# A change to a kernel

A Trainium2 kernel in raw Bass. Each change is traced through the code before it is run; then its result is given, and at the end why.

## The inputs

From the reference program:

~~~python
D_MODEL = 1024
BATCH = 1
SEQ = 256
DEPTH = 2
HEAD_DIM = 64
MIX_WIDTH = D_MODEL
DIFF_WIDTH = MIX_WIDTH // 2
MOBA_WIDTH = MIX_WIDTH - DIFF_WIDTH
DIFF_HEADS = DIFF_WIDTH // (2 * HEAD_DIM)
DIFF_V_DIM = 2 * HEAD_DIM
MOBA_HEADS = MOBA_WIDTH // HEAD_DIM
PROJ_WIDTH = 3 * DIFF_WIDTH + 3 * MOBA_WIDTH
N_BIAS_HEADS = DIFF_HEADS + MOBA_HEADS
D_FF = ((8 * D_MODEL // 3 + 127) // 128) * 128
CONV_WIDTH = 3
DIFF_Q_BLOCK = 128
MOBA_BLOCK = 256
MOBA_TOPK = 3
MOBA_Q_CHUNK = 64
REL_BUCKETS = 32
REL_MAX_EXACT = REL_BUCKETS // 2
REL_MAX_DISTANCE = 1024
NORM_EPS = 1e-6
N_HEADS = 8
HEAD_DIM_2 = 128
D_ATTN = N_HEADS * HEAD_DIM_2
Q_BLOCK = 128
FORGET_BIAS = 2.0
D_RNN = D_MODEL
N_RNN_BLOCKS = 16
RNN_BLOCK = D_RNN // N_RNN_BLOCKS
CONV_WIDTH_2 = 4
LRU_C = 8.0
D_FF_2 = 2816
N_IN = 3 * D_ATTN + N_HEADS + 2 * D_RNN + 2 * D_MODEL
_drawn_inputs = setup_inputs
def setup_inputs(seed=0):
    out = dict(first_inputs(seed))
    for name, value in second_inputs(seed + 1).items():
        if name != "x":
            out[name + "_2"] = value
    return out
def setup_inputs(seed=0):
    import zlib
    import numpy as np
    out = dict(_drawn_inputs(seed))
    spreads = {}
    factors = {'ln_attn_g': 3.287,
     'qk_norm_g': 4.87,
     'diff_subln_g': 5.6,
     'ln_ffn_g': 4.079,
     'conv_b': 3.971,
     'ffn1_norm_2': 5.185,
     'mix_norm_2': 4.953,
     'q_norm_2': 8.0,
     'k_norm_2': 8.0,
     'conv_b_2': 3.241,
     'lru_b_a_2': 8.0,
     'lru_b_x_2': 8.0,
     'ffn2_norm_2': 5.849}
    for name, (base, spread) in spreads.items():
        noise = np.random.default_rng([zlib.crc32(name.encode()), seed]).standard_normal(out[name].shape)
        drawn = base * np.exp(spread * noise) if base else spread * noise
        out[name] = __import__('jax').numpy.asarray(drawn.astype(out[name].dtype))
    for name, factor in factors.items():
        out[name] = (out[name] * factor).astype(out[name].dtype)
    return out
~~~

## The kernel

This version passes the check below. Parts that the changes do not touch are left out, as marked.

~~~python
import math
from contextlib import ExitStack
import concourse.bass as bass
from concourse import mybir
F32 = mybir.dt.float32
F32R = mybir.dt.float32r
BF16 = mybir.dt.bfloat16
ALU = mybir.AluOpType
ACT = mybir.ActivationFunctionType
AX_X = mybir.AxisListType.X
P = 128
LAYERS = 2
SEQ = 256
TB = SEQ // P
D = 1024
KT = D // P
# ... lines 17 to 19 left out
CW = 512
STEPS = 6
# ... lines 22 to 27 left out
BIAS_HEADS = 12
HD1 = 64
HD2 = 128
# ... lines 31 to 35 left out
U_FFN, U_WIN, U_WOUT, U_MIX = 33, 12, 4, 40
# ... lines 37 to 45 left out
K_ID, K_TRI, K_ONEU, K_MASK, K_N = 0, 128, 256, 512, 768
# ... lines 47 to 54 left out
        self.eng, self.sem, self.n = eng, sem, 0
    def link(self, ins):
        self.n += 1
        ins.then_inc(self.sem, 1)
        return self.n
    def wait(self, n=None):
        self.eng.wait_ge(self.sem, self.n if n is None else n)
# ... lines 62 to 66 left out
def build_program(nc, a, out):
    with ExitStack() as ctx:
        def sb(name, shape, dt=F32):
            return ctx.enter_context(nc.sbuf_tensor(name, shape, dt))
        def sem(name):
            return ctx.enter_context(nc.semaphore(name))
# ... lines 73 to 77 left out
        y_hi, y_lo = sb("y_hi", [P, KT, SEQ], F32R), sb("y_lo", [P, KT, SEQ], F32R)
# ... lines 79 to 81 left out
        tmp = sb("tmp", [P, 3072])
        t4 = sb("t4", [P, 1024])
# ... lines 84 to 92 left out
        eps = sb("eps", [P, 1])
        neglam = sb("neglam", [P, LAYERS])
        ss = sb("ss", [P, TB])
        std = sb("std", [P, TB])
        rstd = sb("rstd", [P, TB])
        gss = sb("gss", [P, 16])
        gstd = sb("gstd", [P, 16])
        grstd = sb("grstd", [P, 16])
        warm = sb("warm", [1, 4])
# ... lines 102 to 107 stand in the diff
        ident, tri = cst[:, K_ID:K_ID + P], cst[:, K_TRI:K_TRI + P]
        one_u = cst[:, K_ONEU:K_ONEU + 256]
        mask = cst[:, K_MASK:K_MASK + 256]
        bias = big[:, 0:3 * D].rearrange("p (h k) -> p h k", h=BIAS_HEADS)
# ... lines 112 to 122 left out
        def staged(n):
            return stage[:, 1024 * (n % 2):1024 * (n % 2 + 1)].rearrange("p (t c) -> p t c", t=TB)
        sq = t4[:, :].rearrange("p (t c) -> p t c", t=TB)
# ... lines 126 to 129 left out
        xr_t = v_flat.rearrange("p (t s) -> p t s", t=KT)
# ... lines 131 to 137 stand in the diff
        part_sum = stage[:, :].rearrange("p (t c) -> p t c", t=TB)
        sig = big[:, 2 * D:3 * D].rearrange("p (t c) -> p t c", t=TB)
        prow = tmp[:, 0:1024].rearrange("p (n l c) -> p n l c", n=4, l=LAYERS)
# ... lines 141 to 145 left out
        by_key = nc.dram_tensor("by_key", (LAYERS, H2, 384), F32, kind="Internal").ap()
        bank = [ctx.enter_context(nc.psum_tensor(f"bank{i}", [P, 512], F32)) for i in range(8)]
        A, B, C, E = 0, 2, 4, 6
        raw_full = [sem(f"raw_full{s}") for s in range(NS)]
        hi_ready, lo_ready, part_done = sem("hi_ready"), sem("lo_ready"), sem("part_done")
        half_done = sem("half_done")
        x_ready, turned_x, rh_hi, rh_ready = sem("x_ready"), sem("turned_x"), sem("rh_hi"), sem("rh_ready")
        ss_ready, rstd_ready = sem("ss_ready"), sem("rstd_ready")
        silu_ready, prod_ready, turned_g = sem("silu_ready"), sem("prod_ready"), sem("turned_g")
        g_hi_ready, g_ready = sem("g_hi_ready"), sem("g_ready")
# ... lines 156 to 171 stand in the diff
            sem("f_done"), sem("f_staged"), sem("f_turned"), sem("f_abs"), sem("f_exp"), sem("f_ready"), sem("f_summed"), sem("f_copied"),
            sem("decay_ready"))
        st_by_key, ld_decay = sem("st_by_key"), [sem(f"ld_decay{n}") for n in range(3)]
        gate_in, sig_ready, part_ready, merged_ready, turned_m, m_hi, m_ready = (
            sem("gate_in"), sem("sig_ready"), sem("part_ready"), sem("merged_ready"), sem("turned_m"), sem("m_hi"),
            sem("m_ready"))
        side_loaded, gates_loaded, lin_cleared = sem("side_loaded"), sem("gates_loaded"), sem("lin_cleared")
# ... lines 179 to 203 left out
        def pair_at(where, p):
            block, layer = where
            return 8 * layer + p if block == 1 else 8 * LAYERS + 4 * layer + p
# ... lines 207 to 218 left out
            return ((block, layer + 1) if layer + 1 < LAYERS or block == 2 else (2, 0)), 0
# ... lines 220 to 225 stand in the diff
            return bank[x_banks(where, n)[k % 4]][:, SEQ * (k // 4):SEQ * (k // 4) + SEQ]
        def acc(t, c):
            return bank[C + 2 * c + t]
# ... lines 229 to 232 left out
        def _(sp):
            sp.dma_start(ident, a["const_main"][:, K_ID:K_ID + P]).then_inc(ld_ident, 16)
# ... lines 235 to 375 left out
        def _(pe):
            def three(out_, lh, ll, rh, rl, start, stop):
                pe.matmul(out_, lh, rh, start=start, stop=False, skip_group_check=True)
                pe.matmul(out_, lh, rl, start=False, stop=False, skip_group_check=True)
# ... lines 380 to 386 stand in the diff
                    if ready is not None and t == 0:
                        pe.wait_ge(rh_ready, ready + k + 1)
# ... lines 389 to 397 left out
                    mm.then_inc(part_done, 1)
# ... lines 399 to 404 stand in the diff
                    for kk in range(4):
                        mm = tile(1, kk)
# ... lines 407 to 630 left out
            def turn_staged(n, ready, at, banks):
                pe.wait_ge(ready, at)
                src = staged(n)
                for b in range(2):
                    for i in range(2):
                        for t in range(TB):
                            c = (2 * b + i) * P
                            mm = pe.transpose(bank[banks + b][:, i * SEQ + t * P:i * SEQ + (t + 1) * P],
                                              src[:, t, c:c + P], ident)
                    mm.then_inc(turned_q, 1)
            def scores(where, p):
# ... lines 642 to 651 left out
                for m in range(2):
# ... lines 653 to 659 left out
                    pe.matmul(s[:, 0:256], qk[r, qt, 128:256], qk[r, kt, 0:256], start=True, stop=True,
                              skip_group_check=True)
                    mm = pe.matmul(s[:, 256:384], qk[r, qt, 0:128], qk[r, kt, 0:128], start=True, stop=True,
                                   skip_group_check=True)
# ... lines 664 to 681 stand in the diff
                pe.wait_ge(pt_ready, pair_at(where, 3) + 1)
                for t in range(TB):
                    for p in range(4):
                        o = bank[A + t][:, p * P:(p + 1) * P]
                        pr = probs_d[:, p, :]
                        if t == 0:
                            mm = pe.matmul(o, pr[:, 0:128], v[:, 0, p * P:(p + 1) * P], start=(p == 0), stop=True,
                                           skip_group_check=True)
                        else:
                            pe.matmul(o, pr[:, 128:256], v[:, 0, p * P:(p + 1) * P], start=(p == 0), stop=False,
                                      skip_group_check=True)
                            mm = pe.matmul(o, pr[:, 256:384], v[:, 1, p * P:(p + 1) * P], start=False, stop=True,
# ... lines 694 to 700 stand in the diff
                        for t in range(TB):
                            c = (2 * b + i) * P
                            mm = pe.transpose(bank[A + b][:, i * SEQ + t * P:i * SEQ + (t + 1) * P],
                                              src[:, t, c:c + P], ident)
# ... lines 705 to 731 stand in the diff
                            pe.wait_ge(qk_ready, q0 + 2 * (c - 2) + t + 1)
                    u = u0 + (c + 2 * (n // 2) if l == 0 and c < 2 else 2 * c + n // 2)
                    quarter(u, n // 2, n % 2, (A, B)[c % 2], r_hi, r_lo,
                            KT * norm_at(where, 0) if c == 0 else None, stored)
                def out_part(n, i):
# ... lines 737 to 745 stand in the diff
                def warm(n):
# ... lines 747 to 826 left out
                part(5, 1)
# ... lines 828 to 852 stand in the diff
                turn_x(where, 1, 0)
# ... lines 854 to 858 left out
            for l in range(LAYERS):
# ... lines 860 to 900 left out
                def turned(n):
                    if n:
                        pe.wait_ge(qk_ready, 8 * LAYERS + 16 * l + 2 * n)
# ... lines 904 to 910 stand in the diff
# ... lines 911 to 1069 left out
        def _(act):
            own = Chain(act, act_own)
            A_ = nc.scalar.activation
            def hi(u, h):
                n = 2 * u + h
                if u < UNITS:
                    if n == 0:
                        act.wait_ge(ld_first, 16)
                    else:
                        act.wait_ge(raw_full[u % NS], landed(u))
                    if n >= NH:
                        act.wait_ge(part_done, n + 1 - NH)
                    A_(w_hi[:, n % NH, :], raw[:, u % NS, HALF * h:HALF * (h + 1)], ACT.Copy).then_inc(hi_ready, 1)
# ... lines 1083 to 1294 left out
            def group_std(count, hd, at):
# ... lines 1296 to 1326 stand in the diff
            loads = [(dst, src, ld_par[kind]) for kind, dst, src in param_loads(a, prow) if kind < 2]
            act.dma_start(loads[0][0], loads[0][1]).then_inc(ld_gain, 16)
            for dst, src, done in loads[1:]:
                act.dma_start(dst, src).then_inc(done, 16)
# ... lines 1331 to 1333 left out
            for l in range(LAYERS):
# ... lines 1335 to 1345 left out
                def lambda_exps():
                    if l == 0:
                        act.wait_ge(lam_sum, 1)
                        A_(lgs[:, 7, 4:8], lgs[:, 7, 0:4], ACT.Exp).then_inc(lam_exp, 1)
                def rnn_logs():
                    if l == 0:
                        act.wait_ge(lam_in, 1)
# ... lines 1353 to 1382 stand in the diff
                       ).then_inc(dn_hi, 1)
# ... lines 1384 to 1406 left out
                hi(u0 + 2, 1)
# ... lines 1408 to 1427 stand in the diff
                hi(u0 + 6, 1)
                rnn_logs()
# ... lines 1430 to 1440 stand in the diff
                hi(u0 + 8, 1)
                store(2, 1)
# ... lines 1443 to 1451 stand in the diff
                hi(u0 + 10, 1)
# ... lines 1453 to 1459 left out
                hi(u0 + 12, 1)
# ... lines 1461 to 1486 stand in the diff
                hi(u0 + 15, 1)
# ... lines 1488 to 1493 left out
            for l in range(LAYERS):
# ... lines 1495 to 1527 left out
                def stage_chunk(n, t):
                    if n == 0:
                        act.wait_ge(rstd_ready, norm_at(where, 1) + 1)
                    if n >= 2 and t == 0:
                        act.wait_ge(turned_q, q0 + 2 * (n - 2) + 2)
                    chunk_wait(u + 2 * n + 1, h + n, t)
                    A_(staged(n)[:, t, :], bank[(A, B)[n % 2] + t][:, :], ACT.Identity, scale=rstd[:, t:t + 1]
                       ).then_inc(rnn_staged, 1)
                def store(n, b):
# ... lines 1537 to 1545 left out
                    for i in range(2):
                        tile = 4 * (n // 2) + 2 * b + i
                        cb = C2_BREST + (KT if n % 2 else 0) + tile
                        last = A_((gr_t if n % 2 else xr_t)[:, tile, :], bank[E + b][:, i * SEQ:(i + 1) * SEQ],
                                  ACT.Gelu_apprx_tanh if n % 2 else ACT.Identity, bias=par2[:, l, cb:cb + 1])
                    last.then_inc(qk_ready, 1)
                def squares_of(n):
# ... lines 1553 to 1559 stand in the diff
                    act.wait_ge(f_done, l + 1)
                    if l:
                        act.wait_ge(st_by_key, 16 * l)
                    A_(sums_f[:, 0:256], bank[C][0:H2, 0:256], ACT.Copy).then_inc(f_staged, 1)
# ... lines 1564 to 1744 left out
        def _(dve):
            own = Chain(dve, dve_own)
            V = nc.vector
            def lo_part(dst, src, hi):
                return V.tensor_tensor(dst, src, hi.bitcast(F32), ALU.subtract)
            def lo(u, h):
                n = 2 * u + h
                if u < UNITS:
                    dve.wait_ge(hi_ready, n + 1)
                    lo_part(w_lo[:, n % NH, :], raw[:, u % NS, HALF * h:HALF * (h + 1)], w_hi[:, n % NH, :]
                            ).then_inc(lo_ready, 1)
# ... lines 1756 to 1777 left out
            def add(src, c, t, scale):
                for a0, n in (((0, 256), (256, 256)) if c == 0 else ((CW, CW),)):
                    V.scalar_tensor_tensor(out=x[:, t, a0:a0 + n], in0=src[:, a0 - CW * c:a0 - CW * c + n], scalar=scale,
                                           in1=x[:, t, a0:a0 + n], op0=ALU.mult, op1=ALU.add
                                           ).then_inc(x_ready, n // 256)
# ... lines 1783 to 1878 left out
            def ffn_conv(where, n, f, u0, h0):
# ... lines 1880 to 2020 left out
# ... lines 2021 to 2027 stand in the diff
                dve.wait_ge(gstd_ready, at + 1)
                own.link(V.reciprocal(grstd[:, 0:count], gstd[:, 0:count]))
                own.wait()
                src = stage[:, 1024 * (n % 2):1024 * (n % 2 + 1)].rearrange("p (g d) -> p g d", d=hd)
                V.tensor_tensor(src, src, grstd[:, 0:count].unsqueeze(2).broadcast_to([P, count, hd]), ALU.mult
                                ).then_inc(done, 1)
            def logits(where, p):
# ... lines 2035 to 2046 left out
                for m in range(2):
# ... lines 2048 to 2052 left out
                    for c, ps, ad in ((0, slice(0, 256), add_), (1, slice(256, 384), low)):
                        n = 2 * m + c
                        last = V.tensor_tensor_reduce(out=probs[:, e, m, ps], in0=bank[C + m][:, ps], in1=ad,
                                                      scale=-1.0, scalar=3e38, op0=ALU.add, op1=ALU.min,
                                                      accum_out=nmax[:, e, n:n + 1])
                last.then_inc(logits_ready, 1)
            def normalise(where, p):
                dve.wait_ge(exp_ready, pair_at(where, p) + 1)
# ... lines 2061 to 2088 stand in the diff
                last.then_inc(att_out, 1)
# ... lines 2090 to 2113 left out
            V.memset(lin_x, 0.0).then_inc(lin_cleared, 1)
# ... lines 2115 to 2120 stand in the diff
                def copy_gains():
                    if l == 0:
                        dve.wait_ge(gain_turned, 1)
                        src = bank[E + 1][:, 0:2 * P].rearrange("p (l c) -> p l c", l=LAYERS)
                        V.tensor_copy(par1[:, :, 0:KT], src[:, :, 0:KT]).then_inc(gain_ready, 1)
# ... lines 2126 to 2190 left out
                def rnn_rest():
                    if l == 0:
# ... lines 2193 to 2196 left out
                        own.link(V.tensor_scalar(par2[:, :, C2_POS:C2_POS + KT], c5, -1.0, None, ALU.mult))
                        own.wait()
# ... lines 2199 to 2209 stand in the diff
                    V.tensor_scalar(v[:, t, off:off + CW], bank[(A, B)[c % 2] + t][:, :], rstd[:, t:t + 1], None,
                                    ALU.mult).then_inc(v_ready, 1)
                def dn_low(b):
                    dve.wait_ge(dn_hi, 2 * l + b + 1)
                    V.scalar_tensor_tensor(out=y_lo[:, 2 * b:2 * b + 2, :], in0=two(A + b),
                                           scalar=par1[:, l, C1_SUB:C1_SUB + 1],
                                           in1=y_hi[:, 2 * b:2 * b + 2, :].bitcast(F32), op0=ALU.mult,
                                           op1=ALU.subtract).then_inc(dn_out, 1)
                def add_out(c, t):
                    chunk_wait(u0 + U_WIN + 2 + c, h0 + 6 + c, t)
                    add(bank[(A, B)[c] + t], c, t, 1.0)
                def low_first(k):
                    if l == 0:
                        norm_lo(where, 0, k)
                copy_gains()
# ... lines 2225 to 2264 left out
                lo(u0 + 7, 1)
# ... lines 2266 to 2272 stand in the diff
                lo(u0 + 9, 1)
                logits(where, 1)
                sums(3)
# ... lines 2276 to 2287 stand in the diff
                lo(u0 + 12, 0)
# ... lines 2289 to 2313 stand in the diff
                lo(u0 + 16, 0)
# ... lines 2315 to 2373 left out
                def stage_chunk(n, t):
                    if t == 0:
                        dve.wait_ge(turned_q, q0 + 2 * (n - 2) + 2)
                        dve.wait_ge(side_loaded, 80 * l + 80)
                    chunk_wait(u + 2 * n + 1, h + n, t)
                    V.scalar_tensor_tensor(out=staged(n)[:, t, :], in0=bank[(A, B)[n % 2] + t][:, :],
                                           scalar=rstd[:, t:t + 1], in1=bqkv[:, CW * (n - 4):CW * (n - 3)],
                                           op0=ALU.mult, op1=ALU.add).then_inc(staged_ready, 1)
# ... lines 2382 to 2385 left out
                def copy_v(c, t):
                    chunk_wait(u + 17 + 2 * c, h + 8 + c, t)
                    V.scalar_tensor_tensor(out=v[:, t, CW * c:CW * (c + 1)], in0=bank[(A, B)[c] + t][:, :],
                                           scalar=rstd[:, t:t + 1], in1=bqkv[:, 2 * D + CW * c:2 * D + CW * (c + 1)],
                                           op0=ALU.mult, op1=ALU.add).then_inc(v_ready, 1)
# ... lines 2391 to 2658 left out
~~~

## The check

Each version is built for the chip and then run in the instruction-level simulator with its race detector on. The run must end, and the outputs must be finite and agree with the reference within bounds. A version can fail by a data race, a semaphore race, a deadlock, NaN or inf, wrong values, a read of memory that it has not written, or a refusal by the build. The simulator fills memory that was never written with NaN and refuses most reads of bytes that still belong to an earlier tile.

## Change 1, to the kernel above

~~~diff
--- before.py
+++ after.py
@@ -102,6 +102,9 @@
         nmax = sb("nmax", [P, 2, 4])
         esum = sb("esum", [P, 2, 4])
         esc = sb("esc", [P, 2, 4])
+        hsum = sb("hsum", [P, 8, 4])
+        hrec = sb("hrec", [P, 8, 4])
+        rsq = sb("rsq", [P, TB, 4])
         lgs = sb("lgs", [P, 8, 16])
         lf = sb("lf", [P, TB * H2])
         sums_f = sb("sums_f", [H2, 384])
@@ -131,7 +134,7 @@
         gr_t = qk[:, 8:16, :]
         probs = tmp[:, 0:1536].rearrange("p (e m k) -> p e m k", e=2, m=2)
         probs_d = tmp[:, 1536:3072].rearrange("p (n k) -> p n k", n=4)
-        probs_t = tmp[:, 1536:2304].rearrange("p (m k) -> p m k", m=2)
+        probs_t = [tmp[:, 1536 + 768 * n:2304 + 768 * n].rearrange("p (m k) -> p m k", m=2) for n in range(2)]
         decay = [d.rearrange("p (m k) -> p m k", m=2) for d in (
             big[:, 3 * D:3 * D + 768], big[:, 3 * D + 768:3 * D + 1536], t4[:, 0:768], tmp[:, 2304:3072])]
         decay01 = big[:, 3 * D:3 * D + 1536].rearrange("p (h k) -> p h k", h=4)
@@ -156,16 +159,17 @@
         spread, factors_ready, scaled = sem("spread"), sem("factors_ready"), sem("scaled")
         conv_main, conv_done, csilu_ready, cprod_ready = (
             sem("conv_main"), sem("conv_done"), sem("csilu_ready"), sem("cprod_ready"))
+        log_ready = sem("log_ready")
         staged_ready, sq_ready, gss_ready, gstd_ready, qn_ready, turned_q, qk_ready = (
             sem("staged_ready"), sem("sq_ready"), sem("gss_ready"), sem("gstd_ready"), sem("qn_ready"),
             sem("turned_q"), sem("qk_ready"))
-        v_ready, q_staged, rnn_staged = sem("v_ready"), sem("q_staged"), sem("rnn_staged")
+        v_ready, rnn_staged = sem("v_ready"), sem("rnn_staged")
         scored, logits_ready, exp_ready, probs_ready, turned_p, pt_ready, pv_done = (
             sem("scored"), sem("logits_ready"), sem("exp_ready"), sem("probs_ready"), sem("turned_p"),
             sem("pt_ready"), sem("pv_done"))
-        att_hi, att_out = sem("att_hi"), sem("att_out")
-        pv_diff, ds_ready, dn_ready, turned_d, dn_hi, dn_out = (
-            sem("pv_diff"), sem("ds_ready"), sem("dn_ready"), sem("turned_d"), sem("dn_hi"), sem("dn_out"))
+        att_hi, att_out, ym_ready, turned_y = sem("att_hi"), sem("att_out"), sem("ym_ready"), sem("turned_y")
+        pv_diff, dn_ready, turned_d, dn_hi, dn_out = (
+            sem("pv_diff"), sem("dn_ready"), sem("turned_d"), sem("dn_hi"), sem("dn_out"))
         lru_conv, lru_lin, lru_gates, lru_m, lru_sqrt, lru_y, lru_hi, lru_done = (
             sem(f"lru_{n}") for n in ("conv", "lin", "gates", "m", "sqrt", "y", "hi", "done"))
         f_done, f_staged, f_turned, f_abs, f_exp, f_ready, f_summed, f_copied, decay_ready = (
@@ -220,6 +224,10 @@
         def att_at(where, p):
             block, layer = where
             return 4 * layer + p - 4 if block == 1 else 4 * LAYERS + 4 * layer + p
+        def probs_at(where, p):
+            return 4 * where[1] + p if where[0] == 1 else 4 * LAYERS + 4 * where[1] + p
+        def side(p, t):
+            return bank[(C, E)[p % 2] + t][:, 384:512]
         def x_banks(where, n):
             return (C, C + 1, E, E + 1) if (where[0] == 1 and n == 1) or where == (1, 0) and n == 0 else (B, B + 1, C, C + 1)
         def x_tile(where, n, k):
@@ -380,7 +388,7 @@
                 return pe.matmul(out_, ll, rh, start=False, stop=stop, skip_group_check=True)
             def nothing():
                 pass
-            def quarter(u, half, n, banks, oh, ol, ready=None, free=None):
+            def quarter(u, half, n, banks, oh, ol, ready=None, free=None, each=None):
                 def tile(t, kk):
                     k = 4 * half + kk
                     s, c = (2 * u + kk // 2) % NH, CW * (kk % 2)
@@ -399,6 +407,8 @@
                 elif n == 0:
                     pe.wait_ge(lo_ready, 2 * u + 2)
                     for kk in range(4):
+                        if each is not None:
+                            each(kk)
                         mm = tile(0, kk)
                     mm.then_inc(half_done, 1)
                 else:
@@ -664,18 +674,24 @@
                 mm.then_inc(scored, 1)
             def turn(where, p):
                 no = pair_at(where, p)
-                pe.wait_ge(probs_ready, no + 1)
-                if p:
+                if where[0] == 1 and p >= 4:
+                    pe.wait_ge(exp_ready, no + 1)
+                else:
+                    pe.wait_ge(probs_ready, probs_at(where, p) + 1)
+                if where[0] == 1 and p < 4:
+                    if p >= 2:
+                        pe.wait_ge(pt_ready, no - 1)
+                elif p:
                     pe.wait_ge(pt_ready, no)
-                if (where[0] == 1 and p > 4) or (where[0] == 2 and p):
+                if where[0] == 2 and p:
                     pe.wait_ge(att_out, att_at(where, p - 1) + 1)
                 if where[0] == 2 and p == 0:
                     pe.wait_ge(qk_ready, 8 * LAYERS + 16 * where[1] + 16)
-                maps = 1 if where[0] == 1 and p < 4 else 2
-                for m in range(maps):
+                maps = (E + p % 2,) if where[0] == 1 and p < 4 else (E, E + 1)
+                for m, b in enumerate(maps):
                     e = probs[:, p % 2, m, :]
                     for c, at in ((0, 256), (1, 0), (2, 128)):
-                        mm = pe.transpose(bank[E + m][:, 128 * c:128 * c + 128], e[:, at:at + 128], ident)
+                        mm = pe.transpose(bank[b][:, 128 * c:128 * c + 128], e[:, at:at + 128], ident)
                 mm.then_inc(turned_p, 1)
             def weigh_diff(where):
                 pe.wait_ge(v_ready, 4 * where[1] + 2)
@@ -694,7 +710,7 @@
                                            skip_group_check=True)
                     mm.then_inc(pv_diff, 1)
             def turn_diff(where):
-                pe.wait_ge(dn_ready, where[1] + 1)
+                pe.wait_ge(dn_ready, 2 * where[1] + 2)
                 src = staged(0)
                 for b in range(2):
                     for i in range(2):
@@ -705,27 +721,42 @@
                     mm.then_inc(turned_d, 1)
             def weigh(where, p):
                 pe.wait_ge(pt_ready, pair_at(where, p) + 1)
-                if where[0] == 1:
-                    pe.wait_ge(v_ready, 4 * where[1] + 4)
-                else:
-                    pe.wait_ge(v_ready, 4 * LAYERS + 4 * where[1] + 4)
+                pe.wait_ge(v_ready, 4 * LAYERS + 4 * where[1] + 4)
+                pt = probs_t[0]
                 for m in range(2):
-                    if where[0] == 1:
-                        o, c0, n = bank[E][64 * m:64 * m + 64, :], 512 + (2 * (p - 4) + m) * 64, 64
-                    else:
-                        o, c0, n = bank[E + m][:, :], (2 * p + m) * P, P
-                    pe.matmul(o[:, 0:256], v[:, 0, c0:c0 + n], probs_t[:, m, 0:256], start=True, stop=False,
+                    o, c0 = bank[E + m][:, :], (2 * p + m) * P
+                    pe.matmul(o[:, 0:256], v[:, 0, c0:c0 + P], pt[:, m, 0:256], start=True, stop=False,
                               skip_group_check=True)
-                    mm = pe.matmul(o[:, 128:256], v[:, 1, c0:c0 + n], probs_t[:, m, 256:384], start=False,
+                    mm = pe.matmul(o[:, 128:256], v[:, 1, c0:c0 + P], pt[:, m, 256:384], start=False,
                                    stop=True, skip_group_check=True)
                 mm.then_inc(pv_done, 1)
+            def weigh_heads(where, p):
+                pe.wait_ge(pt_ready, pair_at(where, p) + 1)
+                pe.wait_ge(v_ready, 4 * where[1] + 4)
+                if p >= 6:
+                    pe.wait_ge(att_out, att_at(where, p - 2) + 1)
+                pt = probs_t[p % 2]
+                for m in range(2):
+                    c0 = 512 + (2 * (p - 4) + m) * 64
+                    pe.matmul(side(p, 0)[:, 64 * m:64 * m + 64], pt[:, m, 0:128], v[:, 0, c0:c0 + 64], start=True,
+                              stop=True, skip_group_check=True)
+                    pe.matmul(side(p, 1)[:, 64 * m:64 * m + 64], pt[:, m, 128:256], v[:, 0, c0:c0 + 64], start=True,
+                              stop=False, skip_group_check=True)
+                    mm = pe.matmul(side(p, 1)[:, 64 * m:64 * m + 64], pt[:, m, 256:384], v[:, 1, c0:c0 + 64],
+                                   start=False, stop=True, skip_group_check=True)
+                mm.then_inc(pv_done, 1)
+            def turn_heads(where, p):
+                pe.wait_ge(ym_ready, 2 * att_at(where, p) + 2)
+                for t in range(TB):
+                    mm = pe.transpose(side(p, t), staged(1)[:, t, P * (p - 4):P * (p - 3)], ident)
+                mm.then_inc(turned_y, 1)
             pe.wait_ge(ld_ident, 16)
             for l in range(LAYERS):
                 where = (1, l)
                 u0 = base(where)
                 q0 = 8 * l
                 def turned(i):
-                    turn_staged(i, qn_ready, 4 * l + i + 1, (A, B)[i % 2])
+                    turn_staged(i, qn_ready, 8 * l + 2 * i + 2, (A, B)[i % 2])
                 def part(c, n):
                     def stored(t):
                         if c >= 2:
@@ -737,9 +768,10 @@
                     def y_tiles(t):
                         pe.wait_ge(dn_out, 2 * l + 2)
                         pe.wait_ge(v_ready, 4 * l + 4)
-                    if n == 2 and i == 0:
-                        pe.wait_ge(att_out, att_at(where, 7) + 1)
-                    quarter(u0 + U_WIN + n, n // 2, i, (A, B)[n % 2], y_hi, y_lo, None, y_tiles if n < 2 else None)
+                    def y_tile(kk):
+                        pe.wait_ge(att_out, att_at(where, 4 + kk) + 1)
+                    quarter(u0 + U_WIN + n, n // 2, i, (A, B)[n % 2], y_hi, y_lo, None, y_tiles if n < 2 else None,
+                            y_tile if n == 2 and i == 0 else None)
                 def first(i):
                     c, n = ((0, 0), (0, 1), (1, 0), (1, 1), (0, 2), (0, 3), (1, 2), (1, 3))[i] if l == 0 else (i // 4, i % 4)
                     part(c, n)
@@ -828,25 +860,29 @@
                 turn(where, 2)
                 scores(where, 4)
                 turn(where, 3)
+                weigh_diff(where)
                 part(5, 2)
-                weigh_diff(where)
                 scores(where, 5)
                 turn(where, 4)
                 part(5, 3)
+                turn_diff(where)
                 scores(where, 6)
-                turn_diff(where)
-                weigh(where, 4)
+                weigh_heads(where, 4)
+                turn(where, 5)
+                turn_heads(where, 4)
+                weigh_heads(where, 5)
                 scores(where, 7)
-                turn(where, 5)
-                weigh(where, 5)
+                turn_heads(where, 5)
+                turn(where, 6)
                 out_part(0, 0)
-                turn(where, 6)
+                weigh_heads(where, 6)
+                turn(where, 7)
                 out_part(0, 1)
-                weigh(where, 6)
+                turn_heads(where, 6)
                 out_part(1, 0)
-                turn(where, 7)
+                weigh_heads(where, 7)
                 out_part(1, 1)
-                weigh(where, 7)
+                turn_heads(where, 7)
                 out_part(2, 0)
                 out_part(2, 1)
                 out_part(3, 0)
@@ -904,7 +940,7 @@
                     if n < 4:
                         turn_staged(n, rnn_staged, 8 * l + 2 * n + 2, E)
                     else:
-                        turn_staged(n, qn_ready, 4 * LAYERS + 4 * l + n - 3, E)
+                        turn_staged(n, qn_ready, 8 * LAYERS + 4 * l + n - 3, E)
                 def turn_merged(c):
                     pe.wait_ge(merged_ready, 4 * l + 2 * c + 2)
                     if c == 0:
@@ -1296,31 +1332,44 @@
                 act.wait_ge(gss_ready, at + 1)
                 A_(gstd[:, 0:count], gss[:, 0:count], ACT.Sqrt, bias=eps[:, :], scale=1.0 / hd
                    ).then_inc(gstd_ready, 1)
+            def group_rstd(count, hd, at):
+                act.wait_ge(gss_ready, at + 1)
+                A_(gstd[:, 0:count], gss[:, 0:count], ACT.Ln, bias=eps[:, :], scale=1.0 / hd).then_inc(log_ready, 1)
+                act.wait_ge(log_ready, at + 1)
+                A_(gstd[:, 0:count], gstd[:, 0:count], ACT.Exp, scale=-0.5).then_inc(gstd_ready, 1)
             def exps(where, p):
                 act.wait_ge(logits_ready, pair_at(where, p) + 1)
                 e = p % 2
                 for m in range(2):
                     for c, cs in ((0, slice(0, 256)), (1, slice(256, 384))):
-                        n = 2 * m + c
+                        n, at = 2 * m + c, 2 * (1 - c) + m
+                        total = hsum[:, p, at:at + 1] if where[0] == 1 else esum[:, e, n:n + 1]
                         last = A_(probs[:, e, m, cs], probs[:, e, m, cs], ACT.Exp, bias=nmax[:, e, n:n + 1],
-                                  scale=-1.0, accum_out=esum[:, e, n:n + 1])
+                                  scale=-1.0, accum_out=total)
                 last.then_inc(exp_ready, 1)
             def copy_turned(where, p):
                 no = pair_at(where, p)
                 act.wait_ge(turned_p, no + 1)
                 if where[0] == 1 and p < 4:
-                    last = A_(probs_d[:, p, :], bank[E][:, 0:384], ACT.Copy)
+                    last = A_(probs_d[:, p, :], bank[E + p % 2][:, 0:384], ACT.Copy)
                 else:
-                    if att_at(where, p):
+                    if where[0] == 1 and p < 6:
+                        act.wait_ge(pv_diff, 2 * where[1] + 2)
+                    elif where[0] == 1:
+                        act.wait_ge(pv_done, att_at(where, p) - 1)
+                    else:
                         act.wait_ge(pv_done, att_at(where, p))
+                    pt = probs_t[p % 2 if where[0] == 1 else 0]
                     for m in range(2):
-                        last = A_(probs_t[:, m, :], bank[E + m][:, 0:384], ACT.Copy)
+                        last = A_(pt[:, m, :], bank[E + m][:, 0:384], ACT.Copy)
                 last.then_inc(pt_ready, 1)
             def att_high(where, p):
-                act.wait_ge(pv_done, att_at(where, p) + 1)
                 if where[0] == 1:
-                    last = A_(y_hi[:, p, :], bank[E][:, 0:SEQ], ACT.Copy)
+                    act.wait_ge(turned_y, att_at(where, p) + 1)
+                    for t in range(TB):
+                        last = A_(y_hi[:, p, t * P:(t + 1) * P], side(p, t), ACT.Copy)
                 else:
+                    act.wait_ge(pv_done, att_at(where, p) + 1)
                     for m in range(2):
                         last = A_(y_hi[:, 2 * p + m, :], bank[E + m][:, 0:SEQ], ACT.Copy)
                 last.then_inc(att_hi, 1)
@@ -1353,30 +1402,23 @@
                         own.link(A_(lgs[:, 1, :], lgs[:, 0, :], ACT.Exp))
                         own.wait()
                         A_(lgs[:, 2, :], lgs[:, 1, :], ACT.Ln, bias=1.0).then_inc(lam_log, 1)
-                def stage_chunk(i, t):
+                def squares_of(i, t):
                     if i == 0:
                         act.wait_ge(rstd_ready, norm_at(where, 0) + 1)
-                    if t == 0 and i >= 2:
-                        act.wait_ge(turned_q, q0 + 2 * (i - 2) + 2)
+                    if t == 0 and 5 * l + i:
+                        act.wait_ge(gss_ready, 5 * l + i)
                     chunk_wait(u0 + (2 if (l, i) == (0, 0) else 2 * i + 1), h0 + i, t)
-                    A_(staged(i)[:, t, :], bank[(A, B)[i % 2] + t][:, :], ACT.Identity, scale=rstd[:, t:t + 1]
-                       ).then_inc(q_staged, 1)
-                def squares_of(i):
-                    if 5 * l + i:
-                        act.wait_ge(gss_ready, 5 * l + i)
-                    act.wait_ge(q_staged, 8 * l + 2 * i + 2)
-                    A_(sq, staged(i), ACT.Square).then_inc(sq_ready, 1)
+                    A_(sq[:, t, :], bank[(A, B)[i % 2] + t][:, :], ACT.Square, scale=rstd[:, t:t + 1]
+                       ).then_inc(sq_ready, 1)
                 def deviations(i):
-                    group_std(16, HD1, 5 * l + i)
-                def stage_diff(t):
+                    group_rstd(16, HD1, 5 * l + i)
+                def squares_diff(t):
+                    if t == 0:
+                        act.wait_ge(gss_ready, 5 * l + 4)
                     act.wait_ge(pv_diff, 2 * l + t + 1)
-                    A_(staged(0)[:, t, :], bank[A + t][:, :], ACT.Copy).then_inc(ds_ready, 1)
-                def squares_diff():
-                    act.wait_ge(ds_ready, 2 * l + 2)
-                    act.wait_ge(gss_ready, 5 * l + 4)
-                    A_(sq, staged(0), ACT.Square).then_inc(sq_ready, 1)
+                    A_(sq[:, t, :], bank[A + t][:, :], ACT.Square).then_inc(sq_ready, 1)
                 def deviations_diff():
-                    group_std(8, HD2, 5 * l + 4)
+                    group_rstd(8, HD2, 5 * l + 4)
                 def dn_high(b):
                     act.wait_ge(turned_d, 2 * l + b + 1)
                     A_(y_hi[:, 2 * b:2 * b + 2, :], two(A + b), ACT.Identity, scale=par1[:, l, C1_SUB:C1_SUB + 1]
@@ -1408,20 +1450,19 @@
                 hi(u0 + 3, 0)
                 hi(u0 + 3, 1)
                 deviation_x(where, 0)
+                nc.scalar.preload_act_table_set("natural_log_exp_and_others")
                 hi(u0 + 4, 0)
                 hi(u0 + 4, 1)
-                stage_chunk(0, 0)
-                stage_chunk(0, 1)
-                squares_of(0)
-                stage_chunk(1, 0)
+                squares_of(0, 0)
+                squares_of(0, 1)
                 deviations(0)
                 wf_high()
                 hi(u0 + 5, 0)
                 hi(u0 + 5, 1)
                 store(0, 0)
-                stage_chunk(1, 1)
                 store(0, 1)
-                squares_of(1)
+                squares_of(1, 0)
+                squares_of(1, 1)
                 lambda_exps()
                 deviations(1)
                 hi(u0 + 6, 0)
@@ -1430,11 +1471,10 @@
                 store(1, 0)
                 store(1, 1)
                 hi(u0 + 7, 0)
-                stage_chunk(2, 0)
+                squares_of(2, 0)
                 hi(u0 + 7, 1)
                 hi(u0 + 8, 0)
-                stage_chunk(2, 1)
-                squares_of(2)
+                squares_of(2, 1)
                 deviations(2)
                 exps(where, 0)
                 store(2, 0)
@@ -1443,9 +1483,8 @@
                 hi(u0 + 9, 0)
                 hi(u0 + 9, 1)
                 hi(u0 + 10, 0)
-                stage_chunk(3, 0)
-                stage_chunk(3, 1)
-                squares_of(3)
+                squares_of(3, 0)
+                squares_of(3, 1)
                 copy_turned(where, 0)
                 deviations(3)
                 exps(where, 1)
@@ -1461,26 +1500,25 @@
                 copy_turned(where, 1)
                 copy_turned(where, 2)
                 copy_turned(where, 3)
+                squares_diff(0)
+                squares_diff(1)
                 exps(where, 4)
-                stage_diff(1)
-                stage_diff(0)
-                squares_diff()
+                deviations_diff()
                 copy_turned(where, 4)
-                deviations_diff()
                 exps(where, 5)
                 dn_high(0)
                 dn_high(1)
+                copy_turned(where, 5)
                 att_high(where, 4)
                 exps(where, 6)
-                copy_turned(where, 5)
                 hi(u0 + 13, 0)
                 hi(u0 + 13, 1)
+                copy_turned(where, 6)
+                att_high(where, 5)
                 hi(u0 + 14, 0)
-                att_high(where, 5)
-                copy_turned(where, 6)
                 exps(where, 7)
+                hi(u0 + 14, 1)
                 att_high(where, 6)
-                hi(u0 + 14, 1)
                 copy_turned(where, 7)
                 hi(u0 + 15, 0)
                 att_high(where, 7)
@@ -1553,7 +1591,7 @@
                     at = 5 * LAYERS + 4 * l + n - 4
                     act.wait_ge(staged_ready, 8 * l + 2 * (n - 4) + 2)
                     act.wait_ge(gss_ready, at)
-                    A_(sq, staged(n), ACT.Square).then_inc(sq_ready, 1)
+                    A_(sq, staged(n), ACT.Square).then_inc(sq_ready, 2)
                 def deviations(n):
                     group_std(8, HD2, 5 * LAYERS + 4 * l + n - 4)
                 def forget_copy():
@@ -2021,7 +2059,7 @@
                 lo(u0 + 34, 0)
                 lo(u0 + 34, 1)
             def head_sums(count, hd, at):
-                dve.wait_ge(sq_ready, at + 1)
+                dve.wait_ge(sq_ready, 2 * at + 2)
                 V.tensor_reduce(gss[:, 0:count], t4[:, :].rearrange("p (g d) -> p g d", d=hd), AX_X, ALU.add
                                 ).then_inc(gss_ready, 1)
             def head_scale(n, count, hd, at, done):
@@ -2061,28 +2099,45 @@
                 e = p % 2
                 own.link(V.reciprocal(esc[:, e, :], esum[:, e, :]))
                 own.wait()
-                if where[0] == 1 and p < 4:
-                    l = where[1]
-                    own.link(V.tensor_scalar(esc[:, e, 2:4], esc[:, e, 2:4], neglam[:, l:l + 1], None, ALU.mult))
+                for m in range(2):
                     for c, cs in ((0, slice(0, 256)), (1, slice(256, 384))):
-                        own.link(V.tensor_scalar(probs[:, e, 0, cs], probs[:, e, 0, cs], esc[:, e, c:c + 1], None,
-                                                 ALU.mult))
-                    own.wait()
-                    for c, cs in ((0, slice(0, 256)), (1, slice(256, 384))):
-                        last = V.scalar_tensor_tensor(out=probs[:, e, 0, cs], in0=probs[:, e, 1, cs],
-                                                      scalar=esc[:, e, 2 + c:3 + c], in1=probs[:, e, 0, cs],
-                                                      op0=ALU.mult, op1=ALU.add)
-                else:
-                    for m in range(2):
-                        for c, cs in ((0, slice(0, 256)), (1, slice(256, 384))):
-                            n = 2 * m + c
-                            last = V.tensor_scalar(probs[:, e, m, cs], probs[:, e, m, cs], esc[:, e, n:n + 1], None,
-                                                   ALU.mult)
+                        n = 2 * m + c
+                        last = V.tensor_scalar(probs[:, e, m, cs], probs[:, e, m, cs], esc[:, e, n:n + 1], None,
+                                               ALU.mult)
                 last.then_inc(probs_ready, 1)
+            def combine(where, p):
+                l, e = where[1], p % 2
+                dve.wait_ge(exp_ready, pair_at(where, p) + 1)
+                own.link(V.reciprocal(hrec[:, p, :], hsum[:, p, :]))
+                own.wait()
+                first_, second = (src[:, p, :].rearrange("p (t m) -> p m t", m=2)[:, m, :]
+                                  for m, src in ((0, hsum), (1, hrec)))
+                own.link(V.scalar_tensor_tensor(out=esc[:, e, 0:2], in0=first_, scalar=neglam[:, l:l + 1], in1=second,
+                                                op0=ALU.mult, op1=ALU.mult))
+                own.wait()
+                for t, cs in ((1, slice(0, 256)), (0, slice(256, 384))):
+                    last = V.scalar_tensor_tensor(out=probs[:, e, 0, cs], in0=probs[:, e, 1, cs],
+                                                  scalar=esc[:, e, t:t + 1], in1=probs[:, e, 0, cs],
+                                                  op0=ALU.mult, op1=ALU.add)
+                last.then_inc(probs_ready, 1)
+            def recips(where, p):
+                dve.wait_ge(exp_ready, pair_at(where, p) + 1)
+                own.link(V.reciprocal(hrec[:, p, :], hsum[:, p, :]))
+                own.wait()
+            def scale_heads(where, p):
+                dve.wait_ge(pv_done, att_at(where, p) + 1)
+                if p == 4:
+                    dve.wait_ge(turned_q, 8 * where[1] + 8)
+                for t in range(TB):
+                    V.tensor_tensor(staged(1)[:, t, P * (p - 4):P * (p - 3)].rearrange("p (m d) -> p m d", m=2),
+                                    side(p, t).rearrange("p (m d) -> p m d", m=2),
+                                    hrec[:, p, 2 * t:2 * t + 2].unsqueeze(2).broadcast_to([P, 2, HD1]), ALU.mult
+                                    ).then_inc(ym_ready, 1)
             def att_low(where, p):
                 dve.wait_ge(att_hi, att_at(where, p) + 1)
                 if where[0] == 1:
-                    last = lo_part(y_lo[:, p, :], bank[E][:, 0:SEQ], y_hi[:, p, :])
+                    for t in range(TB):
+                        last = lo_part(y_lo[:, p, t * P:(t + 1) * P], side(p, t), y_hi[:, p, t * P:(t + 1) * P])
                 else:
                     for m in range(2):
                         last = lo_part(y_lo[:, 2 * p + m, :], bank[E + m][:, 0:SEQ], y_hi[:, 2 * p + m, :])
@@ -2115,6 +2170,7 @@
             for l in range(LAYERS):
                 where = (1, l)
                 u0, h0 = base(where), half0(where)
+                q0 = 8 * l
                 def lo_first(u, h):
                     if l == 0:
                         lo(u, h)
@@ -2199,11 +2255,39 @@
                 def sums(i):
                     head_sums(16, HD1, 5 * l + i)
                 def scale(i):
-                    head_scale(i, 16, HD1, 5 * l + i, qn_ready)
+                    dve.wait_ge(gstd_ready, 5 * l + i + 1)
+                    own.link(V.tensor_tensor(grstd[:, :].rearrange("p (t g) -> p t g", t=TB),
+                                             gstd[:, :].rearrange("p (t g) -> p t g", t=TB),
+                                             rstd[:, :].unsqueeze(2).broadcast_to([P, TB, 8]), ALU.mult))
+                    own.wait()
+                    if i >= 2:
+                        dve.wait_ge(turned_q, q0 + 2 * (i - 2) + 2)
+                    for t in range(TB):
+                        V.tensor_tensor(staged(i)[:, t, :].rearrange("p (g d) -> p g d", d=HD1),
+                                        bank[(A, B)[i % 2] + t][:, :].rearrange("p (g d) -> p g d", d=HD1),
+                                        grstd[:, 8 * t:8 * t + 8].unsqueeze(2).broadcast_to([P, 8, HD1]), ALU.mult
+                                        ).then_inc(qn_ready, 1)
+                def diff_recips():
+                    return hrec[:, 0:4, :].rearrange("p h (t m) -> p m t h", m=2)[:, 0, :, :]
+                def square_recips():
+                    own.link(V.tensor_tensor(rsq[:, :, :], diff_recips(), diff_recips(), ALU.mult))
                 def sums_diff():
-                    head_sums(8, HD2, 5 * l + 4)
+                    dve.wait_ge(sq_ready, 2 * (5 * l + 4) + 2)
+                    own.link(V.tensor_reduce(gss[:, 0:8], t4[:, :].rearrange("p (g d) -> p g d", d=HD2), AX_X, ALU.add))
+                    own.wait()
+                    V.tensor_tensor(gss[:, 0:8].rearrange("p (t h) -> p t h", t=TB),
+                                    gss[:, 0:8].rearrange("p (t h) -> p t h", t=TB), rsq[:, :, :], ALU.mult
+                                    ).then_inc(gss_ready, 1)
                 def scale_diff():
-                    head_scale(0, 8, HD2, 5 * l + 4, dn_ready)
+                    dve.wait_ge(gstd_ready, 5 * l + 4 + 1)
+                    own.link(V.tensor_tensor(grstd[:, 0:8].rearrange("p (t h) -> p t h", t=TB),
+                                             gstd[:, 0:8].rearrange("p (t h) -> p t h", t=TB), diff_recips(), ALU.mult))
+                    own.wait()
+                    for t in range(TB):
+                        V.tensor_tensor(staged(0)[:, t, :].rearrange("p (h d) -> p h d", d=HD2),
+                                        bank[A + t][:, :].rearrange("p (h d) -> p h d", d=HD2),
+                                        grstd[:, 4 * t:4 * t + 4].unsqueeze(2).broadcast_to([P, 4, HD2]), ALU.mult
+                                        ).then_inc(dn_ready, 1)
                 def copy_v(c, t):
                     off = CW * (c - 4)
                     chunk_wait(u0 + 2 * c + 1, h0 + c, t)
@@ -2266,7 +2350,7 @@
                 sums(2)
                 logits(where, 0)
                 scale(2)
-                normalise(where, 0)
+                combine(where, 0)
                 lo(u0 + 8, 0)
                 lo(u0 + 8, 1)
                 lo(u0 + 9, 0)
@@ -2276,12 +2360,13 @@
                 lo(u0 + 10, 0)
                 scale(3)
                 logits(where, 2)
-                normalise(where, 1)
+                combine(where, 1)
                 logits(where, 3)
-                normalise(where, 2)
+                combine(where, 2)
                 lo(u0 + 10, 1)
                 lo(u0 + 11, 0)
-                normalise(where, 3)
+                combine(where, 3)
+                square_recips()
                 copy_v(4, 0)
                 copy_v(4, 1)
                 lo(u0 + 11, 1)
@@ -2289,25 +2374,29 @@
                 lo(u0 + 12, 1)
                 logits(where, 4)
                 copy_v(5, 0)
-                normalise(where, 4)
+                recips(where, 4)
+                copy_v(5, 1)
                 logits(where, 5)
                 sums_diff()
                 scale_diff()
-                copy_v(5, 1)
+                recips(where, 5)
                 logits(where, 6)
-                normalise(where, 5)
-                att_low(where, 4)
+                scale_heads(where, 4)
                 dn_low(0)
                 dn_low(1)
-                normalise(where, 6)
+                scale_heads(where, 5)
+                recips(where, 6)
+                logits(where, 7)
+                att_low(where, 4)
                 lo(u0 + 13, 0)
                 lo(u0 + 13, 1)
                 att_low(where, 5)
-                logits(where, 7)
+                scale_heads(where, 6)
+                recips(where, 7)
+                lo(u0 + 14, 0)
                 att_low(where, 6)
-                normalise(where, 7)
-                lo(u0 + 14, 0)
                 lo(u0 + 14, 1)
+                scale_heads(where, 7)
                 lo(u0 + 15, 0)
                 att_low(where, 7)
                 lo(u0 + 15, 1)
~~~

### Trace

1. Hunks in order.
 - New SBUF `hsum`, `hrec` [P,8,4] and `rsq` [P,TB,4], 288 bytes per partition.
 - `probs_t` becomes two halves of `tmp[:, 1536:3072]`.
 - Semaphores: `log_ready`, `ym_ready`, `turned_y` added; `q_staged`, `ds_ready` removed.
 - `probs_at` counts; `side(p, t)` is columns 384:512 of banks C+t (p even) or E+t (p odd).
 - `quarter` gains `each`; `turn` has new waits and alternates E/E+1 for p<4.
 - `weigh` serves block 2 only; `weigh_heads` and `turn_heads` are new; `qn_ready`, `dn_ready` go two per chunk; PE order moves.
 - ACT: `group_rstd` (Ln, Exp), sums into `hsum`, squares taken from PSUM, new order.
 - DVE: `combine`, `recips`, `scale_heads`, new `scale`, `sums_diff`, `scale_diff`, new order.

2. Counts. `sq_ready`: block 1 gives two per chunk, five chunks per layer; block 2 gives 2 at once; `head_sums` waits `2 * at + 2`. At l=1, i=0, at=5, the wait is 12 after 10 earlier increments. `qn_ready`: 8 per layer; block 2 starts at `8 * LAYERS`, one per chunk from `head_scale`. `dn_ready`: two per layer, wait `2 * where[1] + 2`. `probs_ready`: four per block-1 layer, then 8+4l+p in block 2. `log_ready`: 5 per layer, wait at+1. These agree.

3. Do `gss` and `gstd` survive? Ln finishes before `act.wait_ge(log_ready, at + 1)` passes, so later squares, and the next sums, follow its read of `gss`. Exp works in place after that wait. In `sums_diff` the reduce is linked and waited for, and only the multiply increments `gss_ready`. `rsq` was linked before `recips(4)`, whose `own.wait()` covers it.

4. Softmax algebra. `at = 2 * (1 - c) + m`: c=0 (queries 128:256) goes to 2+m, c=1 to m, so a row of `hsum` is (t m). `combine` forms neglam·sum0/sum1 in `esc[:, e, 0:2]`, using t=1 for `slice(0, 256)`. The map is then e0 + e1·esc, i.e. sum0 times the wanted map. `sums_diff` multiplies the squares by the squared 1/sum0, and `scale_diff` multiplies the inverse deviation by 1/sum0. `diff_recips()` has shape [p,t,h], matching gss's (t h). Likewise `scale` applies rstd after a deviation computed from squares with `scale=rstd`. The values close.

5. Transposed probabilities. `turn` puts e[256:384] in block 0, e[0:128] in block 1, e[128:256] in block 2. `weigh_heads` multiplies block 0 with v[:,0] for t=0, and blocks 1 and 2 with v[:,0] and v[:,1] for t=1. The second product uses `start=False` directly after its own `start=True` on the same queue. The m=1 `start=True` clears bits of the bank, but the m=0 group is already closed; the Trainium skill's PSUM page says bits, not data, are cleared. Values stand.

6. `probs_t` reuse. Both halves lie over `probs_d`. `copy_turned` for p=4,5 waits `pv_diff` 2l+2, so all `weigh_diff` reads are over. p=6 waits `pv_done` 4l+1 (pair 4 done), p=7 waits 4l+2. Closed.

7. `side` bytes. `scale_heads` reads after `pv_done`; `turn_heads` overwrites after both `ym_ready` increments; `att_high` waits `turned_y`; `att_low` waits `att_hi`; `weigh_heads` 6 and 7 wait `att_out` for p-2. `scores` and `turn` write only columns 0:384. Staged(1) is free by `turned_q` 8l+8. Staged(0) in `scale_diff` follows `pv_diff`, later on PE than chunk 2's transposes. No byte overlap is unordered.

8. Do two engines meet in one bank? `weigh_heads(4)` follows `scores(6)` and writes bank C, columns 384:512, while `logits(6)` may read C, columns 0:384; no semaphore separates these. The Trainium skill's PSUM page makes this a collision on silicon even for disjoint columns. Whether the simulator's detector works by bank or by bytes cannot be read from the code. `x_tile` places tiles k and k+4 in one bank, and the helpers work per tile, which hints that same-bank neighbours already exist, but their lines are left out. This stays open as a risk.

9. E and E+1 for p<4. Turn 2 waits `pt_ready` no-1, so copy 0 is done; turn 3 the same for copy 1; turn 4 waits for copy 3. Dropping the `att_out` wait for p>4 is covered since outputs moved to `side`. `turn` p≥4 reads `probs` after `exp_ready`, its last writer now. The wait in `logits` against `turn(p-2)` is left out.

10. Cycle test, first part. PE `weigh_diff` needs copy 3 and `copy_v(4, *)`; neither needs `part(5, 2)`. ACT squares follow `pv_diff`, then exps 4. DVE: `logits(4)`, `copy_v(5, 0)` after part(5,2), `recips(4)`, `copy_v(5, 1)` after part(5,3), which follows turn 4 and exps 4. `logits(5)`, sums, deviations, `scale_diff`, then PE `turn_diff`. Then scores 6, weigh 4, turn 5 (exps 5), DVE `logits(6)`, `scale_heads(4)`, PE `turn_heads(4)`. ACT `copy_turned(5)` releases weigh 5; `att_high(4)` and exps 6 follow. No cycle.

11. Second part. DVE `scale_heads(5)`, `recips(6)`, `logits(7)` (scores 7 precedes on PE), `att_low(4)`. PE turn 6, `out_part(0, 0)`, weigh 6 needs copy 6 and `att_low(4)`. Turn 7 needs exps 7, which follow `hi(u0 + 14, 0)`. That `hi` waits `part_done` 2u0+29-NH, counting part_done as halves consumed; before turn 7, through `out_part(0, 0)`, 2u0+25 halves are consumed. NH≥4 is needed. NH is left out. Earlier, `hi(u0 + 8, 0)` precedes chunk 2's t=1 squares and `hi(u0 + 10, 0)` chunk 3's; with NH=6 they ask for 2u0+11 and 2u0+15, exactly the half being consumed at those chunks. So 6 is likely, not proved.

12. Tail. `turn_heads(6)` after `out_part(0, 1)` frees `att_high(6)`, copy 7, weigh 7, `scale_heads(7)`, `turn_heads(7)`. `hi(u0 + 15, 0)` with NH=6 needs 2u0+25, met by `out_part(0, 0)`. `out_part(2, 0)` has half 1, so kk gives y tiles 4+kk, and `y_tile` waits `att_out` 4l+kk+1. Closed.

13. Operands. Each DVE operation on `side` or a bank has one PSUM tensor, as the skill's PSUM page demands. The Ln and Exp share one set by the skill's ScalarE page, and the preload comes after `deviation_x`. Nothing here is illegal on the printed lines.

14. Weighing. Data order, counts and algebra close. The riskiest new access is `side` in banks shared with scores and turned maps; bytes are ordered by `ym_ready`, `turned_y` and `att_out`, while bank-level sharing stays open. Next is the `hi(u0 + 14, 0)` wait if NH were below 4. The forecast is a pass, with a bank conflict as the main alternative.

Verdict before the run: it passes the check (chance of passing: 66 in 100).

### Result

The version failed with a data race.

~~~text
PsumBankConflict: PSUM bank conflict (core 0): DVE READ(bank4) and the earlier PE WRITE(bank4) both use PSUM bank 4, partitions 0-31, and nothing orders them: the earlier instruction is PE instruction #427 and engine DVE is only synchronized with PE instructions through #423.
Prior Instruction I-1299 :  PE Matmult out=[dt.float32@bank4_set+448:[[512, 128], [1, 64]]] in=[dt.float32@v_set+576:[[2048, 128], [1, 64]], dt.float32@tmp_set+1920:[[3072, 128], [1, 128]]] start_tensor_calc=True stop_tensor_calc=True tile_size=(128, 128) tile_position=(0, 0) 
Current Instruction I-15320 : DVE TENSOR_TENSOR_REDUCE_ADD_MIN wait:S[turned_p]>=5 out=[dt.float32@tmp_set:[[3072, 128], [1, 256]], dt.float32@nmax_set:[[8, 128], [1, 1]]] in=[dt.float32@bank4_set:[[512, 128], [1, 256]], dt.float32@big_set+2303:[[5120, 128], [-1, 256]], 300000000000000000000000000000000000000, -1] isa_opcode=174 verify=True op_name=TENSOR_TENSOR_REDUCE_ADD_MIN rd1_en=True subdim=0 shape=CustomDveShape.TTSS imm2=0.0 row=1 perf_max=0 stateful=False 
~~~

## Trying a fix

Step 8 found this: PE #427 is `weigh_heads(4)` writing `side(4, 0)`, columns 448:512 of bank4, while `logits(6)` reads columns 0:256; DVE knows PE through #423. The same slip recurs at `scores(7)` against `att_high(4)`, and `turn(7)` against `att_low(5)`.

~~~diff
--- before.py
+++ after.py
@@ -684,4 +684,6 @@
                 elif p:
                     pe.wait_ge(pt_ready, no)
+                if where[0] == 1 and p == 7:
+                    pe.wait_ge(att_out, att_at(where, 5) + 1)
                 if where[0] == 2 and p:
                     pe.wait_ge(att_out, att_at(where, p - 1) + 1)
@@ -868,8 +870,10 @@
                 turn_diff(where)
                 scores(where, 6)
+                pe.wait_ge(logits_ready, pair_at(where, 6) + 1)
                 weigh_heads(where, 4)
                 turn(where, 5)
                 turn_heads(where, 4)
                 weigh_heads(where, 5)
+                pe.wait_ge(att_hi, att_at(where, 4) + 1)
                 scores(where, 7)
                 turn_heads(where, 5)
~~~

The first wait puts `logits(6)` before `weigh_heads(4)`; the others put `att_high(4)` before `scores(7)` and `att_low(5)` before `turn(7)`. Each awaited event needs only earlier PE work: `scores(6)`, `turn_heads(4)` and `turn(6)`. Counts follow the existing pair numbering. The remaining risk is a left-out wait, NH below the likely 6, or a value fault hidden by the early stop. A pass is likely. Chance of passing: 83 in 100.

The patched version passed the check.

The run confirms a kernel that builds, ends and agrees with the reference; it was not run on a chip. The patch cures the fault and keeps `side`. It gives up the overlap of `weigh_heads(4)` with `logits(6)`, of `scores(7)` with `att_high(4)`, and of `turn(7)` with `att_low(5)`. No run tested the `att_hi` and `att_out` waits alone, so their need rests on the printed order and, for `scores(7)`, on the assumption that the left-out lines of `scores` use the banks that `logits` reads and hold no wait for `att_high(4)`. The forecast's "NH below the likely 6" guessed at a left-out line.

## Why change 1 failed

The deciding rule is on the Trainium skill's PSUM page: two engines that access one bank and quadrant must be ordered, and disjoint columns do not excuse them. Before the change, `weigh` wrote heads to `bank[E]`, not to the score banks, and `turn` waited `att_out` of the previous pair for p > 4.

By that page, a TensorE write that meets a VectorE read in time raises `PSUM_COLLISION` and spoils the read.

The trace in hindsight. Step 8 named the place and the missing semaphore, then left it open because "Whether the simulator's detector works by bank or by bytes cannot be read from the code". Step 14 ranked it as a risk instead of the fault. The bank rule that step 8 cites was enough to expect a failure, and the `x_tile` hint proved nothing about unordered accesses.

Step 7 compared bytes only, so it passed over the bank pairs that the patch's `att_hi` and `att_out` waits order. Step 9 has the same gap: it calls the dropped `att_out` wait in `turn` covered because outputs moved to `side`, yet for odd p `side` lies in E and E+1, which `turn` writes for these pairs. The patched version restores a wait there for p = 7 alone. `turn(where, 6)` needs none against pair 5's readers, since `scale_heads(where, 5)` comes before `turn_heads(where, 5)` by `ym_ready`, `att_high(where, 5)` follows `copy_turned(where, 6)` on ACT and `att_low` follows `att_high`.

The other risk named, the `hi(u0 + 14, 0)` wait, stands unchanged in the patched version, and that run ended.

To carry over. When a change moves a read or a write into a PSUM bank that another engine also reads or writes, or drops a wait between two such accesses, look for an ordering between every pair by bank and quadrant, since disjoint columns order nothing.
